# A change to a kernel

A Trainium2 kernel in Tile. Each change is traced through the code before it is run; then its result is given, and at the end why.

## The inputs

From the reference program:

~~~python
D_MODEL = 2048
BATCH = 1
SEQ = 256
DEPTH = 1
CHUNK = 64
N_MIXERS = 2
EPS = 1e-6
GLA_HEADS = 4
GLA_KEY_WIDTH = D_MODEL // 2
GLA_VAL_WIDTH = D_MODEL
GLA_DK = GLA_KEY_WIDTH // GLA_HEADS
GLA_DV = GLA_VAL_WIDTH // GLA_HEADS
GLA_GATE_RANK = 16
GLA_GATE_TEMP = 16.0
GLA_IN_WIDTH = 2 * GLA_KEY_WIDTH + 2 * GLA_VAL_WIDTH + GLA_GATE_RANK
S5_WIDTH = D_MODEL // 2
S5_GROUP = 16
S5_GROUPS = S5_WIDTH // S5_GROUP
S5_STATE = 64
S5_DT_MIN = 1e-3
S5_DT_MAX = 1e-1
S5_EIG_CLIP = -1e-4
MLP_HIDDEN = 4 * D_MODEL
kernel_name = "hybrid_gla_s5_stream_block"
~~~

The reference program's inputs, by name, type and shape:

~~~text
x: float32 [1, 256, 2048]
gla_norm: float32 [1, 2048]
gla_w_in: float32 [1, 2048, 6160]
gla_w_gate_up: float32 [1, 16, 1024]
gla_b_gate: float32 [1, 1024]
gla_o_norm: float32 [1, 512]
gla_w_out: float32 [1, 2048, 2048]
s5_norm: float32 [0, 2048]
s5_w_in: float32 [0, 2048, 1024]
s5_lam_re: float32 [0, 64, 64]
s5_lam_im: float32 [0, 64, 64]
s5_log_dt: float32 [0, 64]
s5_b_re: float32 [0, 64, 64, 16]
s5_b_im: float32 [0, 64, 64, 16]
s5_c_re: float32 [0, 64, 16, 64]
s5_c_im: float32 [0, 64, 16, 64]
s5_d: float32 [0, 1024]
s5_w_out: float32 [0, 1024, 4096]
mlp_norm: float32 [1, 2048]
mlp_w_up: float32 [1, 2048, 8192]
mlp_w_down: float32 [1, 8192, 2048]
final_norm: float32 [2048]
~~~

## The kernel

This version passes the check below.

~~~python
from collections import deque
from contextlib import ExitStack
import concourse.bass as bass
import concourse.tile as tile
from concourse import mybir
from concourse._compat import with_exitstack
from concourse.masks import make_identity
F32 = mybir.dt.float32
F32R = mybir.dt.float32r
AF = mybir.ActivationFunctionType
ALU = mybir.AluOpType
P = 128
T = 256
NT = T // P
D = 2048
KT = D // P
HEADS = 4
DK = 256
DV = 512
KEYW = HEADS * DK
RANK = 16
CHUNK = 64
GATE_TEMP = 16.0
HID = 8192
EPS = 1e-6
G = 1024
GT = 512
WMAX = G + RANK
SLOT = 1088
OFF = 48
ROUNDS = HID // D
WARM = 9
FINE = 3
@with_exitstack
def tile_gla_mlp(ctx, tc, x, xt, cols, w_vg, w_in, w_gate, w_out, w_up, w_down, final_norm, out):
    nc = tc.nc
    const = ctx.enter_context(tc.tile_pool(name="const", bufs=1))
    big = ctx.enter_context(tc.tile_pool(name="big", bufs=2))
    mid = ctx.enter_context(tc.tile_pool(name="mid", bufs=1))
    wpool = ctx.enter_context(tc.tile_pool(name="wpool", bufs=4))
    tmp = ctx.enter_context(tc.tile_pool(name="tmp", bufs=2))
    st = ctx.enter_context(tc.tile_pool(name="st", bufs=4))
    acc_p = ctx.enter_context(tc.tile_pool(name="acc_p", bufs=6, space=bass.MemoryType.PSUM))
    aux_p = ctx.enter_context(tc.tile_pool(name="aux_p", bufs=2, space=bass.MemoryType.PSUM))
    def acc_banks(n):
        return [acc_p.tile([P, 512], F32, tag="acc", name="acc") for _ in range(n)]
    def aux_bank():
        return aux_p.tile([P, 512], F32, tag="aux", name="aux")
    side = deque()
    def pump(n=1):
        with tc.issue_after(last_hi[0].ins), tc.issue_after(last_lo[0].ins):
            for _ in range(n):
                if side:
                    side.popleft()()
    def flush():
        while side:
            side.popleft()()
    last_load, last_hi, last_lo = [None], [None], [None]
    def slots(off=0):
        return [wpool.tile([P, SLOT], F32R, tag=i, name=i)[:, off:] for i in ("hi", "lo")]
    def parts(raw, n, to, pieces=None):
        hi, lo = to
        for s in (slice(*p) for p in pieces or [(0, n)]):
            last_hi[0] = nc.scalar.copy(hi[:, s], raw[:, s])
            last_lo[0] = nc.vector.tensor_tensor(lo[:, s], raw[:, s], hi[:, s].bitcast(F32), op=ALU.subtract)
        return hi, lo
    def weights(src, n, pieces=None, room=None, skip=0, keep=False, off=0):
        to = room or slots(off)
        raw = wpool.tile([P, WMAX], F32, tag="raw", name="raw", bufs=5)
        for s in (slice(*p) for p in pieces or [(0, n)]):
            dst = raw[:, s]
            if len(src.shape) == 3:
                dst = dst.rearrange("p (i c) -> p i c", i=2)
                last_load[0] = nc.sync.dma_start(out=dst, in_=src)
            else:
                last_load[0] = nc.sync.dma_start(out=dst, in_=src[:, s])
        both = parts(raw, n, to, pieces or [(skip, n)])
        return (raw, both) if keep else both
    def halves(o, x, w, first, last):
        n = w.shape[-1]
        for c in range(0, n, T) if n % T == 0 else (0,):
            m = slice(c, c + T) if n % T == 0 else slice(0, n)
            nc.tensor.matmul(o[:, m], x, w[:, m], start=first and c == 0, stop=last, skip_group_check=True)
    def natural(ah, al, source, n, cuts, pumps=1, ahead=None, even=(0, 8)):
        acc = acc_banks(NT * len(cuts))
        acc = [acc[t * len(cuts) : (t + 1) * len(cuts)] for t in range(NT)]
        for kt in range(KT):
            wh, wl = weights(source(kt), n, ahead and ahead(kt), off=0 if kt in even else 16)
            for t in range(NT):
                sh, sl = (a[:, kt, t * P : (t + 1) * P] for a in (ah, al))
                for i, (s, w) in enumerate(((sh, wh), (sh, wl), (sl, wh))):
                    for c, (lo, hi) in enumerate(cuts):
                        halves(acc[t][c], s, w[:, lo:hi], kt == 0 and i == 0, kt == KT - 1 and i == 2)
            if kt < KT - 1:
                pump(pumps)
        return acc
    def turned(ah, al, w, c0, even=(0, 4)):
        acc = acc_banks(GT // P // 2)
        for kp in range(KT // 2):
            wh, wl = weights(w[2 * kp * P : 2 * (kp + 1) * P, c0 : c0 + GT].rearrange("(i p) c -> p i c", p=P), 2 * GT, off=0 if kp in even else OFF)
            for i in range(2):
                kt = 2 * kp + i
                for j in range(GT // P):
                    s = slice(i * GT + j * P, i * GT + (j + 1) * P)
                    o = acc[j // 2][:, j % 2 * T : (j % 2 + 1) * T]
                    for n, (u, m) in enumerate(((wh, ah), (wh, al), (wl, ah))):
                        nc.tensor.matmul(
                            o, u[:, s], m[:, kt], start=kt == 0 and n == 0 and j % 2 == 0,
                            stop=kt == KT - 1 and n == 2, skip_group_check=True,
                        )
                if kt < KT - 1:
                    pump()
        return acc
    HALF = [(0, 512), (512, 1024)]
    def rows(w, c0, n=G, r0=0):
        return lambda kt: w[r0 + kt * P : r0 + (kt + 1) * P, c0 : c0 + n]
    colt = const.tile([P, 44], F32, name="colt")
    nc.scalar.dma_start(out=colt, in_=cols)
    g1 = lambda kt: colt[:, kt : kt + 1]
    g2 = lambda kt: colt[:, KT + kt : KT + kt + 1]
    go = lambda i: colt[:, 2 * KT + i : 2 * KT + i + 1]
    bg = lambda i: colt[:, 2 * KT + 4 + i : 2 * KT + 5 + i]
    ones = const.tile([P, P], F32, name="ones")
    nc.vector.memset(ones, 1.0)
    warm = aux_bank()
    for _ in range(WARM):
        nc.tensor.matmul(warm[:, :P], ones, ones, start=True, stop=True)
    one = const.tile([P, 1], F32, name="one")
    nc.scalar.copy(one, ones[:, :1])
    ident = const.tile([P, P], F32, name="ident")
    make_identity(nc, ident)
    mhalf = const.tile([P, 1], F32, name="mhalf")
    nc.gpsimd.memset(mhalf, -0.5)
    kab = big.tile([P, 2, 8, T], F32, tag="C", name="kab")
    zz = big.tile([P, 2, 8, T], F32, tag="C", name="zz")
    xth, xtl = (big.tile([P, KT, T], F32R, tag="A" + i, name="x" + i, bufs=1) for i in "hl")
    xv = xt.rearrange("(kt p) t -> p kt t", p=P)
    xr = zz.rearrange("p a b t -> p (a b) t")
    cuts = [(0, 264), (264, 528), (528, WMAX)]
    x_done = [0]
    x_loads = {0: 1, 1: 2, 2: 3, 3: 4, 4: 6, 5: 8, 6: 12, 8: KT}
    def input_tile(kt):
        if kt in x_loads:
            s = slice(0 if kt == 0 else x_done[0], x_loads[kt])
            nc.sync.dma_start(out=xr[:, s, :], in_=xv[:, s, :])
            x_done[0] = x_loads[kt]
        nc.scalar.activation(xth[:, kt, :], xr[:, kt, :], AF.Copy, scale=g1(kt))
        nc.vector.scalar_tensor_tensor(
            xtl[:, kt, :], xr[:, kt, :], g1(kt), xth[:, kt, :].bitcast(F32), op0=ALU.mult, op1=ALU.subtract
        )
        return cuts if kt == 0 else [(0, 528), (528, WMAX)] if kt < FINE else None
    h = const.tile([P, NT, D], F32, name="h")
    GR = 64 + RANK
    wgu = mid.tile([GR, KEYW], F32, tag="db", name="wgu")
    wgs = mid.tile([GR, KEYW], F32R, tag="qt", name="wgs")
    r1 = const.tile([P, NT], F32, name="r1")
    r1k = const.tile([P, NT], F32, name="r1k")
    def clear_gate():
        nc.gpsimd.memset(wgu, 0.0)
        nc.gpsimd.memset(gn, 0.0)
    def load_h(t, half):
        c = slice(half * G, (half + 1) * G)
        with tc.issue_after(last_load[0].ins):
            nc.sync.dma_start(out=h[:, t, c], in_=x[t * P : (t + 1) * P, c])
    def load_gate():
        for p in (0, 32, 64):
            nc.scalar.dma_start(out=wgu[p : p + RANK, :], in_=w_gate)
    ms1 = st.tile([P, NT], F32, name="ms1")
    def rsqrt(dst, ms):
        nc.gpsimd.tensor_tensor(dst, ms, mhalf, op=ALU.pow)
    def token_ssq(t):
        nc.scalar.activation(
            kab[:, 0].rearrange("p b c -> p (b c)"), h[:, t, :], AF.Square,
            accum_out=ms1[:, t : t + 1],
        )
    def token_rsqrt():
        nc.vector.tensor_scalar(ms1, ms1, 1.0 / D, EPS, op0=ALU.mult, op1=ALU.add)
        for t in range(NT):
            rsqrt(r1[:, t : t + 1], ms1[:, t : t + 1])
        nc.vector.tensor_scalar(r1k, r1, DK ** -0.5, None, op0=ALU.mult)
    def split_gate():
        nc.scalar.copy(wgs, wgu)
        nc.vector.tensor_tensor(wgs[64:GR, :], wgu[64:GR, :], wgs[64:GR, :].bitcast(F32), op=ALU.subtract)
    nothing = lambda: None
    side.extend([clear_gate] + [nothing] * 4 + [load_gate] + [nothing] * 2 + [split_gate])
    side.extend([lambda t=t, c=c: load_h(t, c) for t in range(NT) for c in range(2)])
    side.extend([lambda: token_ssq(0), lambda: (token_ssq(1), token_rsqrt())])
    vh = big.tile([P, NT, D], F32R, tag="B", name="vh")
    vl = big.tile([P, NT, D], F32R, tag="B", name="vl")
    gn = const.tile([P, NT, GR], F32, name="gn")
    def put_v(bank, n, t, c0):
        nc.scalar.activation(vh[:, t, c0 : c0 + n], bank[:, :n], AF.Copy, scale=r1[:, t : t + 1])
        nc.vector.scalar_tensor_tensor(
            vl[:, t, c0 : c0 + n], bank[:, :n], r1[:, t : t + 1],
            vh[:, t, c0 : c0 + n].bitcast(F32), op0=ALU.mult, op1=ALU.subtract,
        )
    acc = natural(xth, xtl, rows(w_vg, 0, WMAX), WMAX, cuts, ahead=input_tile)
    flush()
    for t in range(NT):
        put_v(acc[t][0], 264, t, 0)
        put_v(acc[t][1], 264, t, 264)
        put_v(acc[t][2], 496, t, 528)
        for p in (0, 32, 64):
            nc.scalar.activation(gn[:, t, p : p + RANK], acc[t][2][:, 496:512], AF.Copy, scale=r1[:, t : t + 1])
    gt = const.tile([GR, T], F32R, name="gt")
    db = None
    dq = const.tile([P, 8, 2], F32, name="dq")
    z0, z1 = (zz[:, i].rearrange("p a t -> p (a t)") for i in range(2))
    z1v = zz[:, 1].rearrange("p a (b s) -> p a b s", b=2)
    z0v = zz[:, 0].rearrange("p a (b s) -> p a b s", b=2)
    z0c = zz[:, 0].rearrange("p a (b s) -> p a b s", b=4)
    def turn_gate():
        b = aux_bank()
        for t in range(NT):
            nc.tensor.transpose(b[:GR, t * P : (t + 1) * P], gn[:, t, :], ident)
        nc.scalar.copy(gt, b[:GR, :T])
        m = slice(32, 32 + RANK)
        nc.vector.tensor_tensor(gt[m, :], b[m, :T], gt[m, :].bitcast(F32), op=ALU.subtract)
    def gate_logits(i):
        b = aux_bank()
        for j in range(2):
            c = 2 * i + j
            nc.tensor.matmul(b[:, j * T : (j + 1) * T], wgs[:, c * P : (c + 1) * P], gt, start=True, stop=True)
        for j in range(2):
            c = 2 * i + j
            o = slice(c * T, (c + 1) * T)
            s = b[:, j * T : (j + 1) * T]
            nc.scalar.activation(z0[:, o], s, AF.Abs, bias=bg(c))
            nc.vector.tensor_scalar(z1[:, o], s, bg(c), 0.0, op0=ALU.add, op1=ALU.min)
    def part(i):
        return slice(i * KEYW, (i + 1) * KEYW), slice(4 * i, 4 * i + 4)
    def gate_exp():
        nc.scalar.activation(z0, z0, AF.Exp, scale=-1.0)
    def gate_ln():
        nc.scalar.activation(z0, z0, AF.Ln, bias=1.0)
    def gate_log(i):
        o, _ = part(i)
        nc.vector.tensor_tensor(z1[:, o], z1[:, o], z0[:, o], op=ALU.subtract)
    def gate_scan(c):
        for lo, hi, before in ((0, P, 0.0), (T - CHUNK, T, 0.0), (P, T - CHUNK, zz[:, 0, c, T - 1 :])):
            nc.vector.tensor_tensor_scan(
                zz[:, 0, c, lo:hi], ones[:, : hi - lo], zz[:, 1, c, lo:hi], before, op0=ALU.mult, op1=ALU.add
            )
    def gate_spans(i):
        _, c = part(i)
        end = z0c[:, c, 1:3, CHUNK - 1 :].to_broadcast([P, 4, 2, P])
        nc.vector.tensor_tensor(z1v[:, c], end, z0v[:, c], op=ALU.subtract)
    def gate_spans_even():
        nonlocal db
        db = mid.tile([P, 8, 2, CHUNK], F32, tag="db", name="db")
        end = z0c[:, :, 0::3, CHUNK - 1 :].to_broadcast([P, 8, 2, CHUNK])
        nc.vector.tensor_tensor(db, end, z0c[:, :, 0::3, :], op=ALU.subtract)
    def gate_decays():
        nc.scalar.activation(z1, z1, AF.Exp, scale=1.0 / GATE_TEMP)
    def gate_decays_even():
        nc.scalar.activation(db, db, AF.Exp, scale=1.0 / GATE_TEMP)
        nc.scalar.activation(dq, z0v[:, :, 1, CHUNK - 1 :: CHUNK], AF.Exp, scale=1.0 / GATE_TEMP)
    gate = [turn_gate]
    gate += [lambda i=i: gate_logits(i) for i in range(4)]
    gate += [gate_exp, gate_ln]
    gate += [lambda i=i: gate_log(i) for i in range(2)]
    gate += [lambda c=c: gate_scan(c) for c in range(8)]
    gate += [lambda i=i: gate_spans(i) for i in range(2)]
    gate += [gate_spans_even, gate_decays, gate_decays_even]
    for g in gate:
        side.extend([g, nothing])
    def decay_k(c):
        kc = kab[:, 0, c].rearrange("p (b s) -> p b s", b=4)
        kb = kab[:, 1, c, :P].rearrange("p (b s) -> p b s", b=2)
        nc.vector.tensor_tensor(kb, kc[:, 0::3], db[:, c], op=ALU.mult)
        nc.vector.tensor_tensor(kab[:, 0, c], kab[:, 0, c], zz[:, 1, c], op=ALU.mult)
    for half in range(2):
        acc = turned(xth, xtl, w_in, KEYW + half * GT)
        for b in range(2):
            c0 = 4 * half + 2 * b
            nc.scalar.copy(kab[:, 0, c0 : c0 + 2], acc[b].rearrange("p (i t) -> p i t", i=2))
    side.extend([lambda c=c: decay_k(c) for c in range(8)])
    QW = T + 3 * CHUNK
    qt = mid.tile([P, 8, QW], F32, tag="qt", name="qt")
    def extend_q(c):
        nc.scalar.copy(qt[:, c, T : T + CHUNK], qt[:, c, CHUNK:P])
        nc.vector.tensor_tensor(
            qt[:, c, T + CHUNK :].rearrange("p (b s) -> p b s", b=2),
            qt[:, c, P:T].rearrange("p (b s) -> p b s", b=2),
            dq[:, c, :].unsqueeze(2).to_broadcast([P, 2, CHUNK]),
            op=ALU.mult,
        )
    for half in range(2):
        acc = turned(xth, xtl, w_in, half * GT)
        for b in range(2):
            c0 = 4 * half + 2 * b
            nc.scalar.copy(qt[:, c0 : c0 + 2, :T], acc[b].rearrange("p (i t) -> p i t", i=2))
        side.extend([lambda c=c: extend_q(c) for c in range(4 * half, 4 * half + 4)])
    ath = [None] * HEADS
    atl = [None] * HEADS
    def scores(hd):
        ba, bb = aux_bank(), aux_bank()
        c0 = 2 * hd
        def mm(o, k, q):
            for c in range(2):
                nc.tensor.matmul(o, kab[:, k[0], c0 + c, k[1] : k[1] + P], q(qt[:, c0 + c]), start=c == 0, stop=c == 1)
        mm(bb[:, P:T], (1, 0), lambda q: q[:, :T].rearrange("p (b s) -> p b s", b=4)[:, 0::3])
        mm(ba[:, CHUNK:T], (0, 0), lambda q: q[:, T:])
        mm(bb[:, :P], (0, P), lambda q: q[:, P:T])
        a_h = tmp.tile([P, 3 * P], F32R, tag="ath", name="ath", bufs=4)
        a_l = tmp.tile([P, 3 * P], F32R, tag="atl", name="atl", bufs=4)
        first, last = slice(0, CHUNK), slice(CHUNK, P)
        for t, parts, b, src, dst, n in (
            (0, slice(0, P), ba, CHUNK, CHUNK, 3 * CHUNK),
            (0, first, bb, P, 0, CHUNK),
            (1, slice(0, P), bb, 0, T, CHUNK),
            (1, last, bb, T - CHUNK, T + CHUNK, CHUNK),
        ):
            o = slice(dst, dst + n)
            nc.scalar.activation(a_h[parts, o], b[parts, src : src + n], AF.Copy, scale=r1[parts, t : t + 1])
            nc.vector.scalar_tensor_tensor(
                a_l[parts, o], b[parts, src : src + n], r1[parts, t : t + 1], a_h[parts, o].bitcast(F32),
                op0=ALU.mult, op1=ALU.subtract,
            )
        for a in (a_h, a_l):
            nc.gpsimd.memset(a[last, :CHUNK].bitcast(F32), 0.0)
            nc.gpsimd.memset(a[first, T + CHUNK :].bitcast(F32), 0.0)
        ath[hd], atl[hd] = a_h, a_l
    side.extend([lambda: None] + [lambda hd=hd: scores(hd) for hd in range(HEADS)])
    acc = natural(xth, xtl, rows(w_in, 3 * KEYW), G, HALF)
    flush()
    for t in range(NT):
        for c in range(2):
            put_v(acc[t][c], 512, t, G + 512 * c)
    on = big.tile([P, NT, D], F32, tag="C", name="on")
    def attend(hd, t):
        o = aux_bank()
        blocks = [(0, 0)] if t == 0 else [(0, P), (1, T)]
        vs = slice(hd * DV, (hd + 1) * DV)
        n = 0
        for src, lo in blocks:
            a_h, a_l = (a[hd][:, lo : lo + P] for a in (ath, atl))
            for s, v in ((a_h, vh), (a_h, vl), (a_l, vh)):
                nc.tensor.matmul(o, s, v[:, src, vs], start=n == 0, stop=n == 3 * len(blocks) - 1)
                n += 1
        ss = st.tile([P, 1], F32, tag="oss", name="oss")
        sq = tmp.tile([P, DV], F32, tag="t512", name="sq", bufs=3)
        nc.scalar.activation(sq, o, AF.Square, scale=r1k[:, t : t + 1], accum_out=ss)
        nc.vector.tensor_scalar(ss, ss, 1.0 / DV, EPS, op0=ALU.mult, op1=ALU.add)
        rs = st.tile([P, 1], F32, tag="ors", name="ors")
        rsqrt(rs, ss)
        nc.vector.tensor_scalar(on[:, t, vs], o, r1k[:, t : t + 1], rs, op0=ALU.mult, op1=ALU.mult)
    side.extend([lambda: None] + [lambda hd=hd, t=t: attend(hd, t) for hd in range(HEADS) for t in range(NT)])
    oth = otl = None
    def gate_out(acc, c0):
        for t in range(NT):
            for c in range(2):
                lo = c0 + 512 * c
                s = tmp.tile([P, 512], F32, tag="t512", name="sr", bufs=3)
                nc.scalar.activation(s, acc[t][c], AF.Silu, scale=r1[:, t : t + 1])
                nc.vector.tensor_tensor(on[:, t, lo : lo + 512], on[:, t, lo : lo + 512], s, op=ALU.mult)
    def turn(src, dh, dl, gain, q):
        b = aux_bank()
        for i in range(2):
            kt = 2 * q + i
            for t in range(NT):
                nc.tensor.transpose(b[:, i * T + t * P : i * T + (t + 1) * P], src[:, t, kt * P : (kt + 1) * P], ident)
        for i in range(2):
            kt = 2 * q + i
            s = b[:, i * T : (i + 1) * T]
            nc.scalar.activation(dh[:, kt, :], s, AF.Copy, scale=gain(kt))
            nc.vector.scalar_tensor_tensor(
                dl[:, kt, :], s, gain(kt), dh[:, kt, :].bitcast(F32), op0=ALU.mult, op1=ALU.subtract
            )
    acc = natural(xth, xtl, rows(w_in, 4 * KEYW), G, HALF)
    flush()
    gate_out(acc, 0)
    oth = big.tile([P, KT, T], F32R, tag="B", name="oth")
    otl = big.tile([P, KT, T], F32R, tag="B", name="otl")
    gain_o = lambda kt: go(kt % 4)
    side.extend([lambda: None] + [lambda q=q: turn(on, oth, otl, gain_o, q) for q in range(4)])
    acc = natural(xth, xtl, rows(w_in, 5 * KEYW), G, HALF)
    flush()
    gate_out(acc, G)
    side.extend([lambda q=q: turn(on, oth, otl, gain_o, q) for q in range(4, 8)])
    hs = const.tile([P, NT, 4], F32, name="hs")
    def add_h(acc, c0):
        for t in range(NT):
            for c in range(2):
                lo = c0 + 512 * c
                nc.vector.tensor_tensor(h[:, t, lo : lo + 512], acc[t][c], h[:, t, lo : lo + 512], op=ALU.add)
    def ssq_h(c0):
        for t in range(NT):
            for c in range(2):
                lo = c0 + 512 * c
                sq = tmp.tile([P, 512], F32, tag="t512", name="sq", bufs=3)
                nc.scalar.activation(sq, h[:, t, lo : lo + 512], AF.Square, accum_out=hs[:, t, lo // 512 : lo // 512 + 1])
    acc = natural(oth, otl, rows(w_out, 0), G, HALF)
    flush()
    add_h(acc, 0)
    hth, htl = (big.tile([P, KT, T], F32R, tag="A" + i, name="h" + i, bufs=1) for i in "hl")
    side.extend([lambda: None] + [lambda q=q: turn(h, hth, htl, g2, q) for q in range(4)])
    side.append(lambda: ssq_h(0))
    acc = natural(oth, otl, rows(w_out, G), G, HALF)
    flush()
    add_h(acc, G)
    side.extend([lambda q=q: turn(h, hth, htl, g2, q) for q in range(4, 8)])
    r2 = const.tile([P, NT], F32, name="r2")
    def scale2():
        ssq_h(G)
        ms2 = st.tile([P, NT], F32, name="ms2")
        nc.vector.reduce_sum(ms2, hs, axis=mybir.AxisListType.X)
        nc.vector.tensor_scalar(ms2, ms2, 1.0 / D, EPS, op0=ALU.mult, op1=ALU.add)
        for t in range(NT):
            rsqrt(r2[:, t : t + 1], ms2[:, t : t + 1])
    def scale2_row():
        b = aux_bank()
        for t in range(NT):
            d = tmp.tile([P, P], F32, tag="t512", name="diag", bufs=3)
            nc.vector.tensor_scalar(d, ident, r2[:, t : t + 1], None, op0=ALU.mult)
            nc.tensor.matmul(b[:, t * P : (t + 1) * P], ones, d, start=True, stop=True)
        nc.scalar.copy(r2row, b[:, :T])
    side.extend([scale2, nothing, scale2_row])
    A11, A12, A21, A22, S3, S1, S2, S4 = range(8)
    KP = KT // 2
    work = mid.tile([P, 3 * G + T], F32, tag="qt", name="work")
    r2row = work[:, 3 * G :]
    work = work[:, : 3 * G].rearrange("p (b c) -> p b c", b=3)
    ends = mid.tile([P, 4, T], F32, tag="db", name="ends")
    def up(r, q, act):
        acc = turned(hth, htl, w_up, r * D + q * GT, even=() if r else (0, 4) if q == 0 else (0,))
        flush()
        f = work[:, 2].rearrange("p (f s) -> p f s", f=8)
        for b in range(2):
            s = tmp.tile([P, 2, T], F32, tag="t512", name="su", bufs=3)
            nc.vector.scalar_tensor_tensor(
                s, acc[b].rearrange("p (i t) -> p i t", i=2), 0.0, r2row.unsqueeze(1).to_broadcast([P, 2, T]),
                op0=ALU.max, op1=ALU.mult,
            )
            nc.scalar.activation(
                f[:, :4].rearrange("p (t i) s -> p i t s", t=2), s.rearrange("p i (t s) -> p i t s", t=2), AF.Square
            )
            sub = lambda o, x, y: nc.vector.tensor_tensor(o, x, y, op=ALU.subtract)
            sub(f[:, S3 : S1 + 1], f[:, A21 : A21 + 1].to_broadcast([P, 2, P]), f[:, A11 : A22 + 1 : 3])
            sub(f[:, S2], f[:, A11], f[:, S1])
            sub(f[:, S4], f[:, A12], f[:, S2])
            oh, ol = (act[q][:, b, i].rearrange("p f s -> p (f s)") for i in range(2))
            nc.scalar.copy(oh, work[:, 2])
            nc.vector.tensor_tensor(ol, work[:, 2], oh.bitcast(F32), op=ALU.subtract)
    def stationary(act, kp, f):
        return [act[kp // 2][:, kp % 2, i, f] for i in range(2)]
    def take(bank, t, lo, n):
        nc.vector.tensor_tensor(h[:, t, lo : lo + n], bank, h[:, t, lo : lo + n], op=ALU.add)
    PLAIN = (0, 1)
    def down(r, half, act):
        c0 = half * G
        plain = [aux_bank(), aux_bank()] if half == 0 else acc_banks(2)
        b32, b74 = acc_banks(2) if half == 0 else [aux_bank(), aux_bank()]
        b16, b50 = acc_banks(2)
        left, right = slice(0, T), slice(T, 2 * T)
        used = set()
        def product(bank, o, a, w, m, last):
            for i, (x, y) in enumerate(((0, 0), (0, 1), (1, 0))):
                halves(bank[:, o], a[x], w[y][:, m], bank.name not in used, last and i == 2)
                used.add(bank.name)
        for kp in range(KP):
            last = kp == KP - 1
            at = lambda f: stationary(act, kp, f)
            w = rows(w_down, c0, G, r * D)
            blocks = lambda i, wi: [
                product(plain[t], slice(0, 512), at((A11, A21)[t] + i), wi, slice(512, G), last and i == 1) for t in range(NT)
            ]
            if kp in PLAIN:
                for i in range(2):
                    wi = weights(w(2 * kp + i), G)
                    blocks(i, wi)
                    product(b32, slice(0, 512), at(A11 + i), wi, slice(0, 512), False)
                    product(b50, right, at(A21 + i), wi, left, False)
                    product(b74, right, at(A21 + i), wi, right, False)
                    pump()
                continue
            raw0, w0 = weights(w(2 * kp), G, skip=T, keep=True)
            product(b16, left, at(A11), w0, right, last)
            blocks(0, w0)
            pump()
            raw1, w1 = weights(w(2 * kp + 1), G, keep=True)
            u = work[:, kp % 2].rearrange("p (f s) -> p f s", f=4)
            add = lambda o, x, y: nc.vector.tensor_tensor(o, x, y, op=ALU.add)
            add(u[:, 0], raw0[:, left], raw0[:, right])
            add(u[:, 1], raw0[:, left], raw1[:, left])
            add(u[:, 2], u[:, 0], raw1[:, left])
            add(u[:, 3], u[:, 2], raw1[:, right])
            wu = parts(work[:, kp % 2], G, slots())
            product(b32, right, at(A12), w1, right, last)
            product(b32, left, at(S4), w1, left, last)
            blocks(1, w1)
            product(b50, left, at(S1), wu, slice(0, T), last)
            product(b74, left, at(S3), wu, slice(T, 2 * T), last)
            product(b16, right, at(S2), wu, slice(2 * T, 3 * T), last)
            product(b74, right, at(A22), wu, slice(3 * T, G), last)
            if not last:
                pump()
        flush()
        for t in range(NT):
            take(plain[t], t, c0 + 512, 512)
        tt = lambda o, x, y: nc.vector.tensor_tensor(o, x, y, op=ALU.subtract)
        nc.scalar.copy(ends[:, 1], b16[:, left])
        tt(ends[:, 3], ends[:, 1], b16[:, right])
        tt(ends[:, 0], b50[:, left], ends[:, 3])
        tt(ends[:, 2], ends[:, 3], b74[:, left])
        take(b32, 0, c0, 512)
        take(b74, 1, c0, 512)
        take(b50[:, right], 1, c0, T)
        for t in range(NT):
            hv = h[:, t, c0 : c0 + 512].rearrange("p (i s) -> p i s", i=2)
            nc.vector.tensor_tensor(hv, hv, ends[:, 0 : t + 2 : t + 1], op=ALU.add)
    for r in range(ROUNDS):
        act = [big.tile([P, 4 * G + 64], F32R, tag="BC"[q // 2], name="act")[:, OFF:-16] for q in range(D // GT)]
        act = [a.rearrange("p (b i f s) -> p b i f s", b=2, i=2, f=8) for a in act]
        for q in range(D // GT):
            up(r, q, act)
        down(r, 0, act)
        if r < ROUNDS - 1:
            down(r, 1, act)
    fb = mid.tile([P, D], F32, tag="qt", name="fb")
    nc.scalar.dma_start(out=fb, in_=final_norm.unsqueeze(0).to_broadcast([P, D]))
    hf = big.tile([P, NT, D], F32, tag="Ah", name="hf", bufs=1)
    fs = const.tile([P, NT, 6], F32, name="fs")
    n_fs = [0] * NT
    def finish(t, lo, n):
        sq = tmp.tile([P, 512], F32, tag="t512", name="sqf", bufs=3)
        nc.scalar.activation(sq[:, :n], h[:, t, lo : lo + n], AF.Square, accum_out=fs[:, t, n_fs[t] : n_fs[t] + 1])
        n_fs[t] += 1
        nc.vector.tensor_tensor(hf[:, t, lo : lo + n], h[:, t, lo : lo + n], fb[:, lo : lo + n], op=ALU.mult)
    side.extend([nothing] * 2 + [lambda t=t, c=c: finish(t, 512 * c, 512) for t in range(NT) for c in range(2)])
    cuts = [HALF, [(0, 512), (512, 768), (768, 1024)]]
    acc = [acc_banks(len(cuts[t])) for t in range(NT)]
    LAST, ROOM = 6, 2
    room = big.tile([P, 2, ROOM, G], F32R, tag="Al", name="room", bufs=1)
    def last_step(kt, w, t, c):
        lo, hi = cuts[t][c]
        a = stationary(act, kt // 2, 2 * t + kt % 2)
        for i, (x, y) in enumerate(((0, 0), (0, 1), (1, 0))):
            halves(acc[t][c], a[x], w[y][:, lo:hi], kt == 0 and i == 0, kt == KT - 1 and i == 2)
    held = []
    for kt in range(KT):
        k = kt - KT + ROOM
        w = weights(rows(w_down, G, G, (ROUNDS - 1) * D)(kt), G, room=k >= 0 and [room[:, i, k, :] for i in range(2)])
        if kt < KT - LAST:
            for t in range(NT):
                for c in range(len(cuts[t])):
                    last_step(kt, w, t, c)
            pump()
        else:
            held.append((kt, w))
    flush()
    for t in range(NT):
        for c, (lo, hi) in enumerate(cuts[t]):
            for kt, w in held:
                last_step(kt, w, t, c)
            if hi == G:
                some = st.tile([P, 1], F32, tag="some", name="some")
                nc.vector.reduce_sum(some, fs[:, t, : n_fs[t]], axis=mybir.AxisListType.X)
                nc.vector.tensor_scalar(some, some, 1.0 / D, EPS, op0=ALU.mult, op1=ALU.add)
            take(acc[t][c][:, : hi - lo], t, G + lo, hi - lo)
            finish(t, G + lo, hi - lo)
        sf = st.tile([P, 1], F32, tag="sf", name="sf")
        nc.vector.tensor_scalar(sf, fs[:, t, n_fs[t] - 1 : n_fs[t]], 1.0 / D, some, op0=ALU.mult, op1=ALU.add)
        rf = st.tile([P, 1], F32, tag="rf", name="rf")
        rsqrt(rf, sf)
        for on_act, lo, hi in ((0, 0, 512), (1, 1280, 1664), (0, 512, 1024), (1, 1664, 2048), (0, 1024, 1280)):
            s = hf[:, t, lo:hi]
            if on_act:
                nc.scalar.activation(s, s, AF.Copy, scale=rf)
            else:
                nc.vector.tensor_scalar(s, s, rf, None, op0=ALU.mult)
            (nc.scalar if on_act else nc.sync).dma_start(out=out[t * P : (t + 1) * P, lo:hi], in_=s)
def kernel(**inputs):
    import numpy as _np
    import concourse.bacc as _bacc
    import concourse.tile as _tile
    from concourse import mybir as _mybir
    from concourse.bass_utils import run_bass_kernel_spmd as _run
    def of(name):
        return _np.asarray(inputs[name])
    order = [0, 1, 3, 2]
    x = of("x").reshape(-1, CHUNK, D)[order].reshape(T, D)
    w_in = of("gla_w_in").reshape(D, -1)
    cols = [of(n).reshape(-1, P) for n in ("gla_norm", "mlp_norm", "gla_o_norm", "gla_b_gate")]
    given = {
        "x": x,
        "xt": x.T,
        "cols": _np.concatenate(cols).T,
        "w_vg": _np.concatenate([w_in[:, 2 * KEYW : 3 * KEYW], w_in[:, 6 * KEYW :]], axis=1),
        "w_in": w_in,
        "w_gate": of("gla_w_gate_up").reshape(RANK, KEYW),
        "w_out": of("gla_w_out").reshape(D, D),
        "w_up": of("mlp_w_up").reshape(D, HID),
        "w_down": of("mlp_w_down").reshape(HID, D),
        "final_norm": of("final_norm").reshape(D),
    }
    nc = _bacc.Bacc("TRN2", target_bir_lowering=False, num_devices=1)
    arrays, args = {}, []
    for name, a in given.items():
        a = _np.ascontiguousarray(a)
        arrays[f"in_{name}"] = a
        args.append(nc.dram_tensor(f"in_{name}", a.shape, _mybir.dt.from_np(a.dtype), kind="ExternalInput").ap())
    args.append(nc.dram_tensor("out_0", (T, D), _mybir.dt.float32, kind="ExternalOutput").ap())
    with _tile.TileContext(nc, schedule_with_timeline_sim=True) as tc:
        tile_gla_mlp(tc, *args)
    r = _run(nc, [arrays], core_ids=[0])
    return r.results[0]["out_0"].reshape(-1, CHUNK, D)[order].reshape(1, T, D)
~~~

## The check

Each version is built for the chip and then run in the instruction-level simulator with its race detector on. The run must end, and the outputs must be finite and agree with the reference within bounds. A version can fail by a data race, a semaphore race, a deadlock, NaN or inf, wrong values, a read of memory that it has not written, or a refusal by the build. The simulator fills memory that was never written with NaN and refuses most reads of bytes that still belong to an earlier tile. Tile gives a tile its slot at its first write; tiles of one tag take their slots in the order in which the code first writes them, while other ready work may be reordered; a deadlock over slots is found when the kernel is built.

## Change 1, to the kernel above

~~~diff
--- before.py
+++ after.py
@@ -27,7 +27,9 @@
 GT = 512
 WMAX = G + RANK
 SLOT = 1088
-OFF = 48
+OFF = 16
+WRAP = 16
+ROW = 288
 ROUNDS = HID // D
 WARM = 9
 FINE = 3
@@ -85,7 +87,7 @@
         acc = acc_banks(NT * len(cuts))
         acc = [acc[t * len(cuts) : (t + 1) * len(cuts)] for t in range(NT)]
         for kt in range(KT):
-            wh, wl = weights(source(kt), n, ahead and ahead(kt), off=0 if kt in even else 16)
+            wh, wl = weights(source(kt), n, ahead and ahead(kt), off=OFF if kt in even else 0)
             for t in range(NT):
                 sh, sl = (a[:, kt, t * P : (t + 1) * P] for a in (ah, al))
                 for i, (s, w) in enumerate(((sh, wh), (sh, wl), (sl, wh))):
@@ -94,7 +96,7 @@
             if kt < KT - 1:
                 pump(pumps)
         return acc
-    def turned(ah, al, w, c0, even=(0, 4)):
+    def turned(ah, al, w, c0, even=(0,)):
         acc = acc_banks(GT // P // 2)
         for kp in range(KT // 2):
             wh, wl = weights(w[2 * kp * P : 2 * (kp + 1) * P, c0 : c0 + GT].rearrange("(i p) c -> p i c", p=P), 2 * GT, off=0 if kp in even else OFF)
@@ -133,10 +135,22 @@
     nc.gpsimd.memset(mhalf, -0.5)
     kab = big.tile([P, 2, 8, T], F32, tag="C", name="kab")
     zz = big.tile([P, 2, 8, T], F32, tag="C", name="zz")
-    xth, xtl = (big.tile([P, KT, T], F32R, tag="A" + i, name="x" + i, bufs=1) for i in "hl")
+    xth, xtl = (
+        big.tile([P, KT * ROW + 32], F32R, tag="A" + i, name="x" + i, bufs=1)[:, OFF : OFF + KT * ROW]
+        .rearrange("p (k t) -> p k t", t=ROW)
+        for i in "hl"
+    )
+    xts = [a[:, :, WRAP : WRAP + T] for a in (xth, xtl)]
+    def wrap_input():
+        nc.scalar.copy(xth[:, :, T : T + WRAP], xth[:, :, :WRAP].bitcast(F32))
+        nc.vector.tensor_copy(xtl[:, :, T : T + WRAP], xtl[:, :, :WRAP].bitcast(F32))
+    def from_bank(dst, bank):
+        b = bank.rearrange("p (i t) -> p i t", i=2)
+        nc.scalar.copy(dst[:, :, WRAP:T], b[:, :, : T - WRAP])
+        nc.vector.tensor_copy(dst[:, :, :WRAP], b[:, :, T - WRAP :])
     xv = xt.rearrange("(kt p) t -> p kt t", p=P)
     xr = zz.rearrange("p a b t -> p (a b) t")
-    cuts = [(0, 264), (264, 528), (528, WMAX)]
+    cuts = [(0, 512), (512, 768), (768, WMAX)]
     x_done = [0]
     x_loads = {0: 1, 1: 2, 2: 3, 3: 4, 4: 6, 5: 8, 6: 12, 8: KT}
     def input_tile(kt):
@@ -144,11 +158,11 @@
             s = slice(0 if kt == 0 else x_done[0], x_loads[kt])
             nc.sync.dma_start(out=xr[:, s, :], in_=xv[:, s, :])
             x_done[0] = x_loads[kt]
-        nc.scalar.activation(xth[:, kt, :], xr[:, kt, :], AF.Copy, scale=g1(kt))
+        nc.scalar.activation(xth[:, kt, :T], xr[:, kt, :], AF.Copy, scale=g1(kt))
         nc.vector.scalar_tensor_tensor(
-            xtl[:, kt, :], xr[:, kt, :], g1(kt), xth[:, kt, :].bitcast(F32), op0=ALU.mult, op1=ALU.subtract
+            xtl[:, kt, :T], xr[:, kt, :], g1(kt), xth[:, kt, :T].bitcast(F32), op0=ALU.mult, op1=ALU.subtract
         )
-        return cuts if kt == 0 else [(0, 528), (528, WMAX)] if kt < FINE else None
+        return [(0, 256), (256, 512), cuts[1], cuts[2]] if kt == 0 else [(0, 512), (512, WMAX)] if kt < FINE else None
     h = const.tile([P, NT, D], F32, name="h")
     GR = 64 + RANK
     wgu = mid.tile([GR, KEYW], F32, tag="db", name="wgu")
@@ -196,12 +210,13 @@
         )
     acc = natural(xth, xtl, rows(w_vg, 0, WMAX), WMAX, cuts, ahead=input_tile)
     flush()
+    wrap_input()
     for t in range(NT):
-        put_v(acc[t][0], 264, t, 0)
-        put_v(acc[t][1], 264, t, 264)
-        put_v(acc[t][2], 496, t, 528)
+        put_v(acc[t][0], 512, t, 0)
+        put_v(acc[t][1], 256, t, 512)
+        put_v(acc[t][2], 256, t, 768)
         for p in (0, 32, 64):
-            nc.scalar.activation(gn[:, t, p : p + RANK], acc[t][2][:, 496:512], AF.Copy, scale=r1[:, t : t + 1])
+            nc.scalar.activation(gn[:, t, p : p + RANK], acc[t][2][:, T : T + RANK], AF.Copy, scale=r1[:, t : t + 1])
     gt = const.tile([GR, T], F32R, name="gt")
     db = None
     dq = const.tile([P, 8, 2], F32, name="dq")
@@ -270,10 +285,10 @@
         nc.vector.tensor_tensor(kb, kc[:, 0::3], db[:, c], op=ALU.mult)
         nc.vector.tensor_tensor(kab[:, 0, c], kab[:, 0, c], zz[:, 1, c], op=ALU.mult)
     for half in range(2):
-        acc = turned(xth, xtl, w_in, KEYW + half * GT)
+        acc = turned(*xts, w_in, KEYW + half * GT)
         for b in range(2):
             c0 = 4 * half + 2 * b
-            nc.scalar.copy(kab[:, 0, c0 : c0 + 2], acc[b].rearrange("p (i t) -> p i t", i=2))
+            from_bank(kab[:, 0, c0 : c0 + 2], acc[b])
     side.extend([lambda c=c: decay_k(c) for c in range(8)])
     QW = T + 3 * CHUNK
     qt = mid.tile([P, 8, QW], F32, tag="qt", name="qt")
@@ -286,10 +301,10 @@
             op=ALU.mult,
         )
     for half in range(2):
-        acc = turned(xth, xtl, w_in, half * GT)
+        acc = turned(*xts, w_in, half * GT)
         for b in range(2):
             c0 = 4 * half + 2 * b
-            nc.scalar.copy(qt[:, c0 : c0 + 2, :T], acc[b].rearrange("p (i t) -> p i t", i=2))
+            from_bank(qt[:, c0 : c0 + 2], acc[b])
         side.extend([lambda c=c: extend_q(c) for c in range(4 * half, 4 * half + 4)])
     ath = [None] * HEADS
     atl = [None] * HEADS
@@ -370,8 +385,10 @@
     acc = natural(xth, xtl, rows(w_in, 4 * KEYW), G, HALF)
     flush()
     gate_out(acc, 0)
-    oth = big.tile([P, KT, T], F32R, tag="B", name="oth")
-    otl = big.tile([P, KT, T], F32R, tag="B", name="otl")
+    oth, otl = (
+        big.tile([P, KT * T + 32], F32R, tag="B", name="ot" + i)[:, OFF : OFF + KT * T].rearrange("p (k t) -> p k t", t=T)
+        for i in "hl"
+    )
     gain_o = lambda kt: go(kt % 4)
     side.extend([lambda: None] + [lambda q=q: turn(on, oth, otl, gain_o, q) for q in range(4)])
     acc = natural(xth, xtl, rows(w_in, 5 * KEYW), G, HALF)
@@ -510,7 +527,7 @@
             hv = h[:, t, c0 : c0 + 512].rearrange("p (i s) -> p i s", i=2)
             nc.vector.tensor_tensor(hv, hv, ends[:, 0 : t + 2 : t + 1], op=ALU.add)
     for r in range(ROUNDS):
-        act = [big.tile([P, 4 * G + 64], F32R, tag="BC"[q // 2], name="act")[:, OFF:-16] for q in range(D // GT)]
+        act = [big.tile([P, 4 * G + 32], F32R, tag="BC"[q // 2], name="act")[:, OFF:-16] for q in range(D // GT)]
         act = [a.rearrange("p (b i f s) -> p b i f s", b=2, i=2, f=8) for a in act]
         for q in range(D // GT):
             up(r, q, act)
@@ -594,7 +611,7 @@
         "w_down": of("mlp_w_down").reshape(HID, D),
         "final_norm": of("final_norm").reshape(D),
     }
-    nc = _bacc.Bacc("TRN2", target_bir_lowering=False, num_devices=1)
+    nc = _bacc.Bacc("TRN2", target_bir_lowering=False, num_devices=1, dynamic_dma_scratch_size=4096)
     arrays, args = {}, []
     for name, a in given.items():
         a = _np.ascontiguousarray(a)
~~~

### Trace

1. Hunks in order.
- Constants: `OFF` goes from 48 to 16, and `WRAP = 16` and `ROW = 288` are new.
- `natural`: the hi/lo slot offset becomes `OFF if kt in even else 0`.
- `turned`: default `even` becomes `(0,)`.
- `xth`/`xtl` (tags Ah, Al) become padded flat tiles viewed as rows of 288. `xts`, `wrap_input` and `from_bank` are new, and the first `cuts` changes.
- `input_tile`: writes `:T` and returns new pieces.
- `wrap_input()` is called after the first `flush()`. `put_v` and the gate copies use new PSUM columns.
- The K and Q projections use `*xts` and `from_bank` into `kab` and `qt`.
- `oth`/`otl` (tag B) get 32 pad columns.
- `act` (tags B, C) has 4G+32 columns instead of 4G+64.
- `Bacc` receives `dynamic_dma_scratch_size=4096`.

2. Do the offsets still fit the slots? A hi/lo slot has `SLOT` = 1088 columns, so at offset 16 there are 1072. The widest use is `WMAX` = 1040 in the first `natural`, at kt = 0 and 8 with offset 16. `turned` uses 1024 at offset 16. The calls in `down` keep offset 0. Split and matmul both index the same returned view, so the offset cannot make them disagree. Closed.

3. Does the padded x view hold its rows? The tile has 16*288+32 = 4640 columns. The slice 16:4624 has 4608 = 16*288, which the rearrange divides exactly. Row kt spans view columns 288kt to 288kt+287; row 15 ends at 4607. `input_tile` writes 0:256 of each row, `wrap_input` writes 256:272, and 272:288 is never written. Readers: `natural` takes `t * P : (t + 1) * P`, at most 255; `xts` takes 16:272. No reader reaches 272, and the outer 16-column pads are outside the view.

4. Who writes 256:272 before `turned` reads it? `wrap_input()` stands after the first `natural` and its flush, and before the `turned` loops, in code order. Its sources `[:, :, :WRAP]` were written by `input_tile` for all sixteen kt, since `ahead(kt)` runs for each. The views come from the same tile, so Tile's read-after-write tracking orders matmul after copy, and copy after split. Neither copy overlaps its own source. The outputs are F32R and the inputs F32 bitcasts; hi and lo were already stored as F32R, so storing them again keeps the values. ScalarE and VectorE both read and write SBUF here. Closed.

5. Is the token rotation undone? Moving column j of `xts` is token j+16 for j = 0..239, and j = 240..255 reads columns 256..271, tokens 0..15. `from_bank` copies bank columns 0..239 to dst 16..255 and 240..255 to dst 0..15. Column 0 gives token 16, 239 gives 255, 240 gives 0, 255 gives 15. For `kab[:, 0, c0:c0+2]` rows are 256 wide; for `qt[:, c0:c0+2]` they are 448 wide, and only 0..255 is written, as the former copy did. `extend_q` fills 256 on, afterwards. The order matches what scores and decays expect.

6. Can the two copies in `from_bank` collide in a bank? ScalarE and VectorE both read the same accumulator bank. The Trainium skill's PSUM page says simultaneous reads by two engines on one bank and quadrant raise a collision even when both are reads. Tile's bank-level tracking serialises same-bank pairs of two engines, and `acc[b]` remains a Tile tile through `rearrange`. Each copy has one PSUM input and a 4-byte SBUF output. Destinations are disjoint. Bank release waits for both accessors. Closed by that tracking.

7. First `natural` with the new cuts: widths 512, 256 and 272, times two t, make six banks, equal to `acc_p` bufs=6. In `halves`, 512 splits at c = 0 and 256; only c = 0 has start. The start clears the bank's bits, so the second half's first write overwrites, and later matmuls accumulate on both. Width 256 goes in one matmul with start; width 272 is not a multiple of 256 and goes whole, ending at 272 of 512. Middle kt = 8 has no start, and kt = 15 stops at i = 2.

8. Pieces: kt = 0 gives 0–256, 256–512, 512–768, 768–1040; kt = 1, 2 give 0–512, 512–1040; later None gives 0–1040. Full coverage, both for the DMA and the split. `cuts` is rebound only near the end, long after these calls.

9. Column mapping of v: bank 0 covers 0..511, bank 1 covers 512..767, bank 2 columns 0..255 cover 768..1023, and columns 256..271 are weight columns 1024..1039, the gate. The copies use `T : T + RANK`, exactly 256:272. vh and vl columns 0..1023 are complete; the later half starts at G.

10. `oth`/`otl`: 4128 columns, slice 16:4112 is 4096 = 16*256. `turn` writes every kt row (q 0..7), and `natural` reads those. The generator makes h then l, two slots of tag B as before, and the lambdas are queued after the binding. `act`: 4128-16-16 = 4096 = 2*2*8*128, so the rearrange holds.

11. Space, bytes per partition. const about 19,424. big: Ah and Al 2*18,560 = 37,120; B and C 4*16,512 = 66,048. mid 4,096+14,336 = 18,432. wpool 2*4*4,352+5*4,160 = 55,616. tmp 3*6,144 = 18,432. st with 32-byte padding 896. Sum 215,968. The Trainium skill's SBUF page gives 224 KiB active less 16 KiB DMA scratch, 212,992; the former kernel is 3,840 lower, 212,128, which agrees with it fitting. The new total needs the scratch reduction: with 4,096 reserved the limit is about 225,100, leaving about 9,100. If that argument sets the reserve, as its name says, it fits.

12. Is the smaller scratch harmful? The scratch carries descriptors of DMAs issued from GpSimd. Every `dma_start` printed is on `nc.sync` or `nc.scalar`, which the Trainium skill says have no SBUF descriptor ring. Only the builder's acceptance of the keyword lies outside the printed lines.

13. Slot cycles? No buffer count or tag order changes. `wrap_input` waits only on input splits already behind it. The added VectorE copy in `from_bank` waits on matmuls whose weight splits precede it in code, so no new back edge appears.

14. Weighing: the riskiest access is the `xts` read of columns 256:272, closed by `wrap_input()` before the first `turned`; the inverse rotation in `from_bank` checks column by column. A residual risk is a refusal over the scratch keyword. The forecast is that it passes.

Verdict before the run: it passes the check (chance of passing: 90 in 100).

### Result

The version passed the check.

## Why change 1 passed

A near version read memory that it had not written, or went out of bounds:

~~~text
RuntimeError: Attempt to read data for sbuf tensor xl_105 (id: 14) accessed memory that's partially uninitialized
~~~

From that version to this one:

~~~diff
--- before.py
+++ after.py
@@ -199,5 +199,5 @@
     side.extend([clear_gate] + [nothing] * 4 + [load_gate] + [nothing] * 2 + [split_gate])
     side.extend([lambda t=t, c=c: load_h(t, c) for t in range(NT) for c in range(2)])
-    side.extend([lambda: token_ssq(0), lambda: (token_ssq(1), token_rsqrt(), wrap_input())])
+    side.extend([lambda: token_ssq(0), lambda: (token_ssq(1), token_rsqrt())])
     vh = big.tile([P, NT, D], F32R, tag="B", name="vh")
     vl = big.tile([P, NT, D], F32R, tag="B", name="vl")
@@ -211,4 +211,5 @@
     acc = natural(xth, xtl, rows(w_vg, 0, WMAX), WMAX, cuts, ahead=input_tile)
     flush()
+    wrap_input()
     for t in range(NT):
         put_v(acc[t][0], 512, t, 0)
~~~

The wrap copies read the first 16 columns of all sixteen rows: `xtl[:, :, :WRAP]`. In each row these columns are written only by `input_tile(kt)`, called through `ahead(kt)` inside the first `natural`. The passing version calls `wrap_input()` after that call and its `flush()`, so row 15 is written before it is read.

The near version put `wrap_input()` in the last `side` entry. The queue holds 1 + 4 + 1 + 2 + 1 = 9 entries, then 4 for `load_h`, then 2: 15 in all. `if kt < KT - 1:` `pump(pumps)` runs at kt 0 to 14, one entry each, so the fifteenth entry is issued at kt = 14. `input_tile(15)` comes later in the code, and row 15 of `xtl` is still unwritten. The message names `xl_105` as partially uninitialized, which fits the VectorE copy; that row 15 was the missing part is the count's result, as the message gives no row.

The rule comes from the code: a read takes its data from writes issued earlier in code order. The message confirms that the simulator refuses the unwritten bytes. The later `turned` calls then find columns 256 to 271 filled, and `from_bank` undoes the 16-token rotation.

The trace in hindsight. The forecast was right. Step 4 decided it: it places `wrap_input()` after the first `natural` and notes that `ahead(kt)` has run for all sixteen kt, which is the order the near version lacked. No step's conclusion is found false, but step 11's sum is slightly low: it pads the `st` tiles to 32 bytes and leaves the `const` tiles unpadded. Padded alike, `const` takes 19,584 bytes and the sum is 216,128, which leaves about 9,000 of about 225,100. Recounted: 16*288+32 = 4640 columns; the former kernel is 3,840 lower, 212,288, which still fits about 212,800. The result settles steps 11 and 12's doubt: the build accepts `dynamic_dma_scratch_size=4096` and finds room. Step 11 relied on the keyword's name for that. Step 6's order on shared banks raised no complaint in the simulator; a chip run is not run.

To carry over. When a copy reads all rows of a tile that a loop fills one row per trip, count the queued entries against the pumps to see on which trip the copy is issued, and check that the last row is written before it.
